# A change to a kernel

A Trainium2 kernel in raw Bass. Each change is traced through the code before it is run; then its result is given, and at the end why.

## The inputs

From the reference program:

~~~python
D_MODEL = 1024
BATCH = 1
SEQ = 128
DEPTH = 1
DEC_BATCH = 1
DEC_SEQ = 512
PAST_LEN = 128
GRID_W = 64
D_SSM = D_MODEL // 2
SSM_CH = 16
N_SSM_GROUPS = D_SSM // SSM_CH
SSM_STATE = 64
D_CONV = D_MODEL // 2
CONV_HEADS = 8
CONV_WIDTH = 3
D_MIX = D_SSM + D_CONV
D_IN = D_SSM + 3 * D_CONV
N_MOD = 6
PEER_HEADS = 8
PEER_NKEYS = 128
PEER_TOPK = 16
PEER_DQ = D_MODEL // 4
N_EXPERTS = PEER_NKEYS ** 2
TOKEN_BLOCK = 128
EPS = 1e-6
kernel_name = "hybrid_s5_shortconv_peer_diffusion_step"
~~~

The reference program's inputs, by name, type and shape:

~~~text
x_prompt: float32 [1, 128, 1024]
x_sample: float32 [1, 512, 1024]
state_ssm_re: float32 [1, 1, 2, 32, 64]
state_ssm_im: float32 [1, 1, 2, 32, 64]
c: float32 [1, 1024]
c_ctx: float32 [1024]
w_mod: float32 [1, 1024, 6144]
b_mod: float32 [1, 6144]
norm1_g: float32 [1, 1024]
norm2_g: float32 [1, 1024]
w_in: float32 [1, 1024, 2048]
lam_re: float32 [1, 2, 32, 64]
lam_im: float32 [1, 2, 32, 64]
log_dt: float32 [1, 2, 32]
b_re: float32 [1, 2, 32, 64, 16]
b_im: float32 [1, 2, 32, 64, 16]
c_re: float32 [1, 2, 32, 16, 64]
c_im: float32 [1, 2, 32, 16, 64]
d_skip: float32 [1, 512]
w_glu: float32 [1, 512, 512]
b_glu: float32 [1, 512]
conv_w: float32 [1, 3, 512]
conv_b: float32 [1, 512]
out_norm_g: float32 [1, 1024]
w_out: float32 [1, 1024, 1024]
w_query: float32 [1, 1024, 2048]
sub_keys: float32 [1, 2, 128, 128]
expert_u: float32 [1, 16384, 1024]
expert_v: float32 [1, 16384, 1024]
final_norm_g: float32 [1024]
~~~

## The kernel

This version passes the check below. Parts that the changes do not touch are left out, as marked.

~~~python
from contextlib import ExitStack
import concourse.bass as bass
from concourse import mybir
F32 = mybir.dt.float32
U32 = mybir.dt.uint32
I32 = mybir.dt.int32
ALU = mybir.AluOpType
ACT = mybir.ActivationFunctionType
AX = mybir.AxisListType
P = 128
D = 1024
KD = D // P
CTX = 128
LAT = 512
T = CTX + LAT
NBLK = T // P
# ... lines 17 to 33 left out
HEADS = 8
TOPK = 16
NKEY = 128
DQ = 256
SLOTS = 8
# ... lines 39 to 48 left out
COL_NF = COL_N2 + KD
# ... lines 50 to 53 left out
NCOL = COL_OG + KD
class Chain:
    def __init__(self, eng, sem, base=0):
        self.eng, self.sem, self.n, self.base = eng, sem, 0, base
    def __call__(self, *instructions, hold=False):
        for ins in instructions:
            self.n += 1
            ins.then_inc(self.sem, 1)
        self.eng.wait_ge(self.sem, self.n + self.base)
        if hold:
            self.eng.nop(nofuse=True)
def build(nc, xT, condT, cols, w_mod, w_u, w_tiles, w_o, ssm, bc, dskip, skT, w_query, table, y_out, st_out, kfull):
    ctx = ExitStack()
    with ctx:
        def sb(name, shape, dt=F32):
            return ctx.enter_context(nc.sbuf_tensor(name, shape, dt))
        def sem(name):
            return ctx.enter_context(nc.semaphore(name))
        bank = [ctx.enter_context(nc.psum_tensor(f"bank{i}", [P, 512], F32)) for i in range(8)]
# ... lines 73 to 77 left out
        hT = hT_r[:, :].rearrange("p (k t) -> p k t", k=KD)
        Y = hT_r[0:NCH, 0:Q * DS].rearrange("p (t c) -> p t c", t=Q)
        xt = x_r[:, :].rearrange("p (k t) -> p k t", k=KD)
# ... lines 81 to 107 left out
        rs = r2[:, 15360:15360 + T]
        rs2 = r1[:, 16384:16384 + T]
        sq = [r2[:, 16000:16000 + T], r2[:, 16640:16640 + T]]
        sq2 = [r1[:, 8192:8192 + T], r1[:, 8192 + T:8192 + 2 * T]]
        rows = r1[:, 0:SLOTS * 2 * D].rearrange("p (s x) -> p s x", s=SLOTS)
        wq = r2[:, 0:KD * 2048].rearrange("p (k m) -> p k m", k=KD)
# ... lines 114 to 121 stand in the diff
        sc2 = mx(2816, 256).rearrange("p (h n) -> p h n", h=2)
        cand = mx(3072, 256)
        cand2 = mx(3328, 256)
        eq = mx(3584, 512)
        diag = mx(4096, 512).rearrange("p (a m) -> p a m", a=4)
        m16 = mx(4608, 32).rearrange("p (h n) -> p h n", h=2)
        i12 = mx(4640, 32).rearrange("p (h n) -> p h n", h=2)
        e16 = mx(4672, 16)
        top = mx(4688, 16)
        hid = mx(4704, 32).rearrange("p (a n) -> p a n", a=2)
        gel = mx(4736, 32).rearrange("p (a n) -> p a n", a=2)
        gate = mx(4768, 32).rearrange("p (a n) -> p a n", a=2)
        g2b = mx(4800, NBLK * KD).rearrange("p (b k) -> p b k", b=NBLK)
        idf = mx(4848, TOPK)
        ident = sb("ident", [P, P])
        ones = sb("ones", [P, P])
        zeros = sb("zeros", [P, P])
        headones = sb("headones", [P, P])
        iota = sb("iota", [P, TOPK])
        colv = sb("colv", [P, NCOL])
# ... lines 142 to 153 left out
        sk = sb("sk", [P, 2, NKEY])
        eps_c = sb("eps_c", [P, 1])
        frs = sb("frs", [P, P])
        small = sb("small", [P, 4])
        i16 = sb("i16", [P, 2, TOPK], U32)
        pos = sb("pos", [P, TOPK], U32)
        ab = sb("ab", [P, TOPK, 2], U32)
        gidx = sb("gidx", [P, 2, TOPK], U32)
        def col(a, n=1):
            return colv[:, a:a + n]
# ... lines 164 to 175 left out
        row_in = [sem(f"row_in{i}") for i in range(SLOTS)]
# ... lines 177 to 198 left out
        h_ready = sem("h_ready")
# ... lines 200 to 216 left out
        y_mm = sem("y_mm")
        y_ev = sem("y_ev")
        y_gelu = sem("y_gelu")
        gt_mm = sem("gt_mm")
        gt_ev = sem("gt_ev")
        glu_sig = sem("glu_sig")
# ... lines 223 to 229 stand in the diff
        qt_ev = sem("qt_ev")
        sc_mm = sem("sc_mm")
        sc_ev = sem("sc_ev")
        cand_ready = sem("cand_ready")
        exp_done = sem("exp_done")
        topk_done = sem("topk_done")
        topk_seq = sem("topk_seq")
        h2c_mm = sem("h2c_mm")
        h2c_ready = sem("h2c_ready")
        dot_done = sem("dot_done")
        gelu_done = sem("gelu_done")
        diag_ready = sem("diag_ready")
        v_done = sem("v_done")
        peer_ev = sem("peer_ev")
        pt_mm = sem("pt_mm")
        x2_ready = sem("x2_ready")
        fsq_ready = sem("fsq_ready")
        fs_mm = sem("fs_mm")
        frt = sem("frt")
        out_ready = sem("out_ready")
        out_dma = sem("out_dma")
        fin_seq = sem("fin_seq")
# ... lines 252 to 257 left out
        MOD_LOAD_AT = [(0, 1), (2, 3), ()]
        NCONV = 3 * KS
        SQ_CONV, SQ_SSM, SQ_2 = KD, KD + KS, KD + 2 * KS
        RT_CONV, RT_SSM, RT_2 = 1, 1 + KS, 2 + KS
        XS_CONV, XS_SSM, XS_2 = KD, KD + KS, KD + KS + 1
        block = ctx.enter_context(nc.Block())
# ... lines 264 to 269 stand in the diff
            CW = MCH * P
            sp.dma_start(cond[:, :, :], condT).then_inc(ld_cond, 16)
            sp.dma_start(colv[:, :], cols).then_inc(ld_cond, 16)
            sp.dma_start(ssmv[:, :, :], ssm).then_inc(ld_ssm, 16)
            sp.dma_start(bcs, bc).then_inc(ld_ssm, 16)
            for n in range(2):
                sp.dma_start(wm[:, n, :, :], w_mod_v[:, :, n * CW:(n + 1) * CW]).then_inc(wm_in[n], 16)
            sp.dma_start(hT, xT).then_inc(ld_x, 16)
            with nc.sync.Fori(1, NM1 // 2) as i:
                for a in range(2):
                    sp.wait_ge(mod_mm, i * 2 + a - 1)
                    sp.dma_start(wm[:, a, :, :], w_mod_v[:, :, bass.ds((i * 2 + a) * CW, CW)]).then_inc(wm_in[a], 16)
            sp.dma_start(wu, w_u).then_inc(ld_wu, 16)
            sp.dma_start(sk[:, :, :], skT).then_inc(ld_sk, 16)
            for n in range(2):
                sp.dma_start(wt[:, n, :, :], w_tiles[n]).then_inc(wt_in[n], 16)
            sp.wait_ge(bpt_mm, 16)
            sp.dma_start(dsk, dskip).then_inc(ld_dsk, 16)
            sp.wait_ge(k_ev, 8)
            sp.dma_start(kfull.rearrange("(q p) x -> p q x", p=2 * GC), Ksb).then_inc(k_out, 16)
            def mod_load(i, j):
                sp.wait_ge(mod_mm, i * NM_BODY + (NM1 + j - 1))
                sp.dma_start(wm[:, j % 2, :, :],
                             w_mod_v[:, :, bass.ds((i * NM_BODY + (NM1 + j)) * CW, CW)]).then_inc(wm_in[j % 2], 16)
            with nc.sync.Fori(0, KS // 2) as i2:
                for e in range(2):
                    i = i2 * 2 + e
                    for r in range(3):
# ... lines 298 to 300 left out
                        sp.wait_ge(z_mm, i * 3 + r + 1)
                        sp.dma_start(wt[:, n % 2, :, :],
                                     w_tiles[bass.ds(i * 3 + (r + 2), 1)].rearrange("a p k m -> p (a k) m")
                                     ).then_inc(wt_in[n % 2], 16)
            sp.wait_ge(y_mm, NG // 4)
            for h in range(2):
                m = slice(4 * h, 4 * h + 4)
                sp.dma_start(wo[:, m, :, :], w_o[:, m, :, :]).then_inc(ld_wo, 16)
            sp.wait_ge(y_ev, NG // 4)
            sp.dma_start(xt, xT).then_inc(ld_x2, 16)
            sp.dma_start(st_out, fin[:, :, :]).then_inc(st_dma, 16)
            for k in range(2, 6):
                sp.dma_start(wq[:, k, :], w_query[:, k, :]).then_inc(ld_wq, 16)
            sp.wait_ge(z_mm, NCONV + KS)
            sp.wait_ge(mix_ready, KS)
            for k in (6, 7):
                sp.dma_start(wq[:, k, :], w_query[:, k, :]).then_inc(ld_wq, 16)
# ... lines 318 to 327 stand in the diff
        def _(pe):
            mm = nc.tensor.matmul
            def mod_step(turn, chunk, a):
                pe.wait_ge(wm_in[a], turn * 16 + 16)
                pe.wait_ge(mod_free, chunk + 1)
                for k in range(KD):
                    last = mm(bank[6 + a][0:2, 0:MCH * P], cond[:, k, :], wm[:, a, k, :], start=(k == 0), stop=(k == KD - 1))
                last.then_inc(mod_mm, 1)
            def mod_turn(chunk, a):
                pe.wait_ge(mod_row, chunk + 1)
                for m in range(MCH):
                    last = mm(bank[6 + a][:, MCH * P + 2 * m:MCH * P + 2 * m + 2], modrow[:, a, m * P:(m + 1) * P],
                              ident[0:2, 0:2], start=True, stop=True)
# ... lines 341 to 343 left out
            with nc.tensor.Fori(0, NM1 // 4) as i:
# ... lines 345 to 348 left out
            def add_squares(first, k, count, w, s, b0, b1):
                pe.wait_ge(sq_ready, first + k + 1)
                mm(bank[b0][:, :], w[:, :], s[(first + k) % 2][:, CTX:T], start=(k == 0), stop=(k == count - 1))
                mm(bank[b1][:, 0:CTX], w[:, :], s[(first + k) % 2][:, 0:CTX], start=(k == 0), stop=(k == count - 1)).then_inc(sq_used, 1)
            def turn_input(g):
# ... lines 354 to 358 left out
                for j in range(4):
                    src = BP[g // 8][:, j % 2, q0 + j // 2, :, :].rearrange("p s c -> p (s c)")
                    last = nc.tensor.transpose(bank[g % 2][:, j * P:(j + 1) * P], src, ident[:, :])
                last.then_inc(bpt_mm, 1)
            for k in range(KD):
                add_squares(0, k, KD, ones, sq, 4, 5)
            for g in range(8):
                turn_input(g)
            with nc.tensor.Fori(NM1 // 4, NM1 // 2) as i:
# ... lines 368 to 372 left out
            for s in range(0, Q, 2):
# ... lines 374 to 377 left out
                for k in range(KD):
                    if s == 0:
                        turn_input(8 + k)
                        pe.wait_ge(h_ready, k + 1)
# ... lines 382 to 442 left out
            for g4 in range(NG // 4):
# ... lines 444 to 446 left out
                for j in range(4):
# ... lines 448 to 452 left out
                    for r in range(2):
                        mm(out, HH[rows_a, :, r, 0, pr], CP[rows_a, r, pr, 1:Q + 1, :].rearrange("p j c -> p (j c)"),
                           start=False, stop=False)
                        last = mm(out, Hb[rows_a, :, r, pr], CP[rows_a, r, NPAIR + pr, 0:Q, :].rearrange("p j c -> p (j c)"),
# ... lines 457 to 464 left out
            for n in range(2 * KS):
# ... lines 466 to 469 left out
                for j in range(4):
                    last = nc.tensor.transpose(bank[2 + n % 2][:, j * NCH:(j + 1) * NCH],
                                               Y[:, 4 * th + j, cb_ * P:(cb_ + 1) * P], ident[0:NCH, 0:NCH])
# ... lines 473 to 479 left out
            for m in range(KS):
                add_squares(SQ_SSM, m, KS, ones, sq2, 4, 5)
            def out_part(m, first, ks):
                for k in ks:
                    mm(bank[m % 2][:, :], wo[:, m, k, :], mix[:, k, CTX:T], start=first and k == ks[0], stop=not first and k == ks[-1])
                for k in ks:
                    last = mm(bank[2 + m % 2][:, 0:CTX], wo[:, m, k, :], mix[:, k, 0:CTX],
# ... lines 487 to 494 left out
            pe.wait_ge(mix_ready, KD)
            for m in range(KD):
                if m >= 2:
                    pe.wait_ge(x1_ready, 2 * (m - 1))
                    out_part(m, True, conv_half)
                out_part(m, False, ssm_half).then_inc(z_mm, 1)
# ... lines 501 to 510 stand in the diff
                for h in range(2):
                    last = nc.tensor.transpose(bank[3][:, h * P:(h + 1) * P], q_s[:, h * P:(h + 1) * P], ident[:, :])
                last.then_inc(qt_mm, 1)
# ... lines 514 to 564 stand in the diff
            link = Chain(act, act_seq)
            act.wait_ge(ld_cond, 32)
            A(cond[:, :, :], cond[:, :, :], ACT.Silu).then_inc(silu_done, 1)
            act.wait_ge(ld_ssm, 32)
            A(sv[:, 0, :], ssmv[:, 2, :], ACT.Exp).then_inc(ssm_act, 1)
            act.wait_ge(ssm_dve, 1)
            A(sv[:, 3, :], sv[:, 1, :], ACT.Exp).then_inc(ssm_act, 1)
            act.wait_ge(ssm_dve, 2)
            A(sv[:, 6, :], sv[:, 4, :], ACT.Sin).then_inc(ssm_act, 1)
            A(sv[:, 7, :], sv[:, 5, :], ACT.Sin).then_inc(ssm_act, 1)
            act.sem_inc(mod_free, 2)
# ... lines 576 to 583 stand in the diff
            def mod_take(chunk, a):
                act.wait_ge(mod_tr, chunk + 1)
                for m in range(MCH):
                    at = chunk * MCH + m
                    last = A(modT[:, bass.ds(at, 1), :].rearrange("p a c -> p (a c)"), bank[6 + a][:, MCH * P + 2 * m:MCH * P + 2 * m + 2],
                             ACT.Identity, bias=colv[:, bass.ds(at + COL_BMOD, 1)])
                last.then_inc(mod_free, 1)
            with nc.scalar.Fori(0, NM1 // 4) as i:
# ... lines 592 to 595 left out
            def take_input(g):
                act.wait_ge(bpt_mm, g + 1)
                A(BPT[:, 2 * g:2 * g + 2, :, :].rearrange("p q r n -> p (q r n)"), bank[g % 2][:, :], ACT.Copy).then_inc(bpt_ev, 1)
            def square(src, place, s):
                if place >= 2:
                    act.wait_ge(sq_used, place - 1)
                A(s[place % 2], src, ACT.Square).then_inc(sq_ready, 1)
            def roots(used, o, b0, b1, width, xs):
# ... lines 604 to 606 left out
                A(o[:, 0:CTX], bank[b1][:, 0:CTX], ACT.Sqrt, scale=1.0 / width, bias=eps_c[:, 0:1]).then_inc(rms_act, 1)
                A(o[:, CTX:T], bank[b0][:, :], ACT.Sqrt, scale=1.0 / width, bias=eps_c[:, 0:1]).then_inc(rms_act, 1)
            def modulate(shift, k, c, lo, hi):
                return A(hT[:, k, lo:hi], hT[:, k, lo:hi], ACT.Identity, scale=gs[:, k, c:c + 1],
                         bias=modT[:, shift * KD + k, c:c + 1])
            act.wait_ge(consts, 1)
            act.wait_ge(ld_x, 16)
            for k in range(KD):
                square(hT[:, k, :], k, sq)
            roots(KD, rs, 4, 5, D, 0)
            for g in range(8):
                take_input(g)
            with nc.scalar.Fori(NM1 // 4, NM1 // 2) as i:
# ... lines 620 to 624 left out
            for k in range(KD):
                act.wait_ge(xs_ready, k + 1)
                modulate(0, k, 0, 0, CTX)
                modulate(0, k, 1, CTX, T).then_inc(h_ready, 1)
                take_input(8 + k)
            for s in range(Q):
                act.wait_ge(u_mm, s + 1)
                A(uc[:, :, s, :], bank[(s + 2) % 4][0:NCH, :].rearrange("p (g c) -> p g c", g=NG), ACT.Copy).then_inc(u_ev, 1)
            for g4 in range(NG // 4):
                act.wait_ge(ut_mm, g4 + 1)
                A(U[:, 4 * g4:4 * g4 + 4, :].rearrange("p g c -> p (g c)"), bank[2 + g4 % 2][:, 0:4 * NCH], ACT.Copy).then_inc(ut_ev, 1)
            act.wait_ge(cp_ready, 1)
            act.wait_ge(bp_ready, 2)
            for g in range(16):
                d, pr = g // 8, (g % 8) * 2
                act.wait_ge(s_mm, g + 1)
                for r in range(2):
# ... lines 642 to 644 left out
                    else:
                        A(HH[:, NCC:0:-1, r, 1, pr:pr + 2], src[:, 0:NCC, :], ACT.Copy)
                        last = A(HH[:, NCH - 1:NCC:-1, r, 1, pr:pr + 2], src[:, NCC + 1:NCH, :], ACT.Copy)
# ... lines 648 to 654 left out
            with nc.scalar.Fori(0, KS) as i:
                act.wait_ge(z_mm, i * 3 + 1)
                act.wait_ge(ch_ev, i + 1)
                A(cc_t[:, CTX:T], bank[0][:, :], ACT.Copy)
                A(cc_t[:, 0:CTX], bank[3][:, 0:CTX], ACT.Copy).then_inc(cc_ev, 1)
# ... lines 660 to 665 left out
            A(Hb[:, 0:NCC, :, :], HH[:, NCC - 1::-1, :, 1, :], ACT.Copy).then_inc(hb_ready, 1)
            A(Hb[:, NCC:NCH, :, :], HH[:, NCH - 1:NCC - 1:-1, :, 1, :], ACT.Copy).then_inc(hb_ready, 1)
# ... lines 668 to 671 left out
            for m in range(KS):
                act.wait_ge(y_ev, 2 * m + 2)
                ym = Y[:, :, m * P:(m + 1) * P]
                A(ym, ym, ACT.Gelu_apprx_tanh).then_inc(y_gelu, 1)
            for n in range(2 * KS):
                act.wait_ge(gt_mm, n + 1)
                cb_, th = n // 2, n % 2
                A(gT[:, cb_, :].rearrange("p (c t) -> p t c", t=Q)[:, 4 * th:4 * th + 4, :],
                  bank[2 + n % 2][:, 0:4 * NCH].rearrange("p (t c) -> p t c", t=4), ACT.Copy).then_inc(gt_ev, 1)
            for m in range(KS):
                act.wait_ge(z_mm, NCONV + m + 1)
                A(mix[:, m, CTX:T], bank[m % 2][:, :], ACT.Sigmoid, bias=col(COL_BGLU + m)).then_inc(glu_sig, 1)
                A(mix[:, m, 0:CTX], bank[2 + m % 2][:, 0:CTX], ACT.Sigmoid, bias=col(COL_BGLU + m)).then_inc(glu_sig, 1)
# ... lines 685 to 688 left out
            roots(SQ_SSM + KS, rs2, 4, 5, DS, 0)
            for k in range(KD):
                act.wait_ge(x1_ready, 2 * k + 2)
                square(xt[:, k, :], SQ_2 + k, sq2)
            roots(SQ_2 + KD, rs2, 4, 5, D, XS_SSM + 1)
            act.wait_ge(mod_ready, 2)
# ... lines 695 to 703 stand in the diff
            def take_qt(t):
                act.wait_ge(qt_mm, t + 1)
# ... lines 706 to 720 stand in the diff
            for k in range(KD):
# ... lines 722 to 756 stand in the diff
            link = Chain(dve, dve_seq)
            tt, ts, stt = V.tensor_tensor, V.tensor_scalar, V.scalar_tensor_tensor
            dve.wait_ge(ld_ssm, 32)
            dve.wait_ge(ssm_act, 1)
            lre, lim, dt = ssmv[:, 0, :], ssmv[:, 1, :], sv[:, 0, :]
            tt(sv[:, 1, :], lre, dt, ALU.mult).then_inc(ssm_dve, 1)
            link(tt(sv[:, 2, :], lim, dt, ALU.mult))
            link(ts(sv[:, 8, :], sv[:, 2, :], 1.0 / TWO_PI, None, ALU.mult))
            link(V.tensor_copy(kint[:, :], sv[:, 8, :]))
            link(V.tensor_copy(sv[:, 8, :], kint[:, :]))
            link(stt(sv[:, 4, :], sv[:, 8, :], -C1, sv[:, 2, :], ALU.mult, ALU.add))
            link(stt(sv[:, 4, :], sv[:, 8, :], -C2, sv[:, 4, :], ALU.mult, ALU.add))
            link(stt(sv[:, 4, :], sv[:, 8, :], -C3, sv[:, 4, :], ALU.mult, ALU.add))
            link(ts(sv[:, 5, :], sv[:, 4, :], TWO_PI / 4, None, ALU.add))
            link(ts(sv[:, 9, :], sv[:, 5, :], TWO_PI / 2, -TWO_PI, ALU.is_gt, ALU.mult))
            link(tt(sv[:, 5, :], sv[:, 5, :], sv[:, 9, :], ALU.add))
# ... lines 773 to 775 left out
            def cmul(o, a, b, t):
                link(tt(o[0], a[0], b[0], ALU.mult), tt(t, a[1], b[1], ALU.mult))
                link(tt(o[0], o[0], t, ALU.subtract))
                link(tt(o[1], a[0], b[1], ALU.mult), tt(t, a[1], b[0], ALU.mult))
                link(tt(o[1], o[1], t, ALU.add))
            link(V.memset(P9[:, 0, 0, :], 1.0), V.memset(P9[:, 0, 1, :], 0.0))
            link(tt(P9[:, 1, 0, :], sv[:, 3, :], sv[:, 7, :], ALU.mult),
                 tt(P9[:, 1, 1, :], sv[:, 3, :], sv[:, 6, :], ALU.mult))
            n = 1
            while n < Q:
                o = [P9[:, n + 1:2 * n + 1, r, :] for r in range(2)]
                x = [P9[:, n:n + 1, r, :].broadcast_to([P, n, NQ]) for r in range(2)]
# ... lines 788 to 790 left out
            link(*[V.tensor_copy(P9r[:, j, :, :], P9[:, Q - j, :, :]) for j in range(Q + 1)])
            link(V.tensor_copy(AR[:, 0, :], P9[:, Q, 0, :]), V.tensor_copy(AR[:, 1, :], P9[:, Q, 0, :]),
                 V.tensor_copy(AI[:, 1, :], P9[:, Q, 1, :]), ts(AI[:, 0, :], P9[:, Q, 1, :], -1.0, None, ALU.mult))
            V.tensor_copy(sv[:, 11, :], sv[:, 3, :]).then_inc(p9_ready, 1)
            link(ts(sv[:, 0, :], P9[:, 1, 0, :], -1.0, None, ALU.add))
            link(tt(sv[:, 1, :], lre, lre, ALU.mult), tt(sv[:, 2, :], lim, lim, ALU.mult))
            link(tt(sv[:, 1, :], sv[:, 1, :], sv[:, 2, :], ALU.add))
            link(V.reciprocal(sv[:, 2, :], sv[:, 1, :]))
            im = P9[:, 1, 1, :]
            link(tt(sv[:, 4, :], sv[:, 0, :], lre, ALU.mult), tt(sv[:, 5, :], im, lim, ALU.mult))
            link(tt(sv[:, 4, :], sv[:, 4, :], sv[:, 5, :], ALU.add))
            link(tt(sv[:, 6, :], im, lre, ALU.mult), tt(sv[:, 7, :], sv[:, 0, :], lim, ALU.mult))
            link(tt(sv[:, 6, :], sv[:, 6, :], sv[:, 7, :], ALU.subtract))
# ... lines 804 to 807 left out
            def chunk_inputs(d):
# ... lines 809 to 814 left out
                V.tensor_copy(sv[:, 9, :], sv[:, 4, :]).then_inc(bp_ready, 1)
            chunk_inputs(0)
            chunk_inputs(1)
            def gains(sc_at, g_at, turn):
                dve.wait_ge(mod_free, turn)
                g = colv[:, g_at:g_at + KD].rearrange("p (k a) -> p k a", a=1).broadcast_to([P, KD, 2])
                stt(gs[:, :, :], modT[:, sc_at * KD:(sc_at + 1) * KD, :], 1.0, g, ALU.add, ALU.mult).then_inc(mod_ready, 1)
# ... lines 822 to 827 left out
            for k in range(KD):
                tt(hT[:, k, :], hT[:, k, :], rs, ALU.mult).then_inc(xs_ready, 1)
# ... lines 830 to 832 left out
            V.tensor_copy(Bd[0:64, :, :, 0:GC], Bb[0:64, :, :, :]).then_inc(bb_ready, 1)
            V.tensor_copy(Bd[64:128, :, :, GC:2 * GC], Bb[64:128, :, :, :]).then_inc(bb_ready, 1)
            dve.wait_ge(ld_dsk, 16)
            dve.wait_ge(ut_mm, NG // 4)
            tt(uc, uc, dsk.rearrange("p (g a c) -> p g a c", g=NG, a=1).broadcast_to([NCH, NG, Q, GC]), ALU.mult).then_inc(ud_ready, 1)
# ... lines 838 to 852 left out
            with nc.vector.Fori(0, KS) as i:
# ... lines 854 to 858 left out
                tt(pr_t[:, 0:CTX], cc_t[:, 0:CTX], bank[4][:, 0:CTX], ALU.mult).then_inc(ch_ev, 1)
# ... lines 860 to 871 left out
                tt(out[:, 0:CTX], cv_t[:, 0:CTX], bank[5][:, 0:CTX], ALU.mult).then_inc(cb_ev, 1)
                dve.wait_ge(cb_ev, i + 2)
            dve.wait_ge(ud_ready, 1)
            for g4 in range(NG // 4):
# ... lines 876 to 882 left out
                if g4 in NORM_AT:
# ... lines 884 to 887 left out
                    V.tensor_copy(small[:, 2:3], eps_c[:, :]).then_inc(xs_ready, 1)
            dve.wait_ge(gt_ev, 2 * KS)
            for m in range(KS):
                dve.wait_ge(glu_sig, 2 * (m + 1))
                tt(mix[:, m, :], mix[:, m, :], gT[:, m, :], ALU.mult).then_inc(glu_ev, 1)
# ... lines 893 to 896 left out
            V.tensor_copy(small[:, 2:3], eps_c[:, :]).then_inc(xs_ready, 1)
            gains(4, COL_N2, NMT // MCH + 2)
            dve.wait_ge(ld_x2, 16)
            for m in range(KD):
                dve.wait_ge(z_mm, NCONV + KS + m + 1)
                g1 = modT[:, 2 * KD + m, :]
                stt(xt[:, m, CTX:T], bank[m % 2][:, :], g1[:, 1:2], xt[:, m, CTX:T], ALU.mult, ALU.add).then_inc(x1_ready, 1)
                stt(xt[:, m, 0:CTX], bank[2 + m % 2][:, 0:CTX], g1[:, 0:1], xt[:, m, 0:CTX], ALU.mult, ALU.add).then_inc(x1_ready, 1)
            dve.wait_ge(x1_ready, 2 * KD)
            unroot(rs2, RT_2, 0)
            tt(hT[:, :, 0:CTX], xt[:, :, 0:CTX], rs2[:, 0:CTX].rearrange("p (a t) -> p a t", a=1).broadcast_to([P, KD, CTX]),
               ALU.mult).then_inc(xs_ready, 1)
            unroot(rs2, RT_2, 1)
            for k in range(KD):
                tt(hT[:, k, CTX:T], xt[:, k, CTX:T], rs2[:, CTX:T], ALU.mult).then_inc(xs_ready, 1)
            for b in range(NBLK):
                last = V.tensor_copy(g2b[:, b, :], modT[:, 5 * KD:6 * KD, min(b, 1)])
            link(last)
            NT = 26
            def best_keys(cl, t):
                dve.wait_ge(sc_ev, t + 1)
                dve.nop(nofuse=True)
                cl(*[V.max(m16[:, h, 0:8], sc[:, h, :]) for h in range(2)], hold=True)
                cl(*[V.max_index(i16[:, h, 0:8], m16[:, h, 0:8], sc[:, h, :]) for h in range(2)],
                   *[V.match_replace(sc2[:, h, :], m16[:, h, 0:8], sc[:, h, :], NEG) for h in range(2)], hold=True)
            def next_keys(cl, t):
                cl(*[V.max(m16[:, h, 8:16], sc2[:, h, :]) for h in range(2)], hold=True)
                cl(*[V.max_index(i16[:, h, 8:16], m16[:, h, 8:16], sc2[:, h, :]) for h in range(2)])
            def best_sums(cl, t):
                c2 = cand.rearrange("p (a b) -> p a b", a=TOPK)
                cl(tt(c2, m16[:, 0, :].rearrange("p (a b) -> p a b", b=1).broadcast_to([P, TOPK, TOPK]),
                      m16[:, 1, :].rearrange("p (a b) -> p a b", a=1).broadcast_to([P, TOPK, TOPK]), ALU.add), hold=True)
                cl(V.max(top[:, 0:8], cand), hold=True)
                cl(V.max_index(pos[:, 0:8], top[:, 0:8], cand), V.match_replace(cand2, top[:, 0:8], cand, NEG), hold=True)
            def next_sums(cl, t):
                cl(V.max(top[:, 8:16], cand2), ts(small[:, 0:1], top[:, 0:1], -1.0, None, ALU.mult), hold=True)
                V.max_index(pos[:, 8:16], top[:, 8:16], cand2).then_inc(cand_ready, 1)
                dve.wait_ge(cand_ready, t + 1)
            def match_places(cl, t):
                cl(ts(ab[:, :, 0], pos[:, :], 4, None, ALU.logical_shift_right), ts(ab[:, :, 1], pos[:, :], 15, None, ALU.bitwise_and),
                   ts(i12[:, 0, :], i16[:, 0, :], float(NKEY), None, ALU.mult), V.tensor_copy(i12[:, 1, :], i16[:, 1, :]))
                cl(tt(e4, ab[:, :, :].rearrange("p k (h j) -> p k h j", j=1).broadcast_to([P, TOPK, 2, TOPK]),
                      iota[:, :].rearrange("p (k h j) -> p k h j", k=1, h=1).broadcast_to([P, TOPK, 2, TOPK]), ALU.is_equal))
            def experts_and_gates(cl, t, par):
                cl(tt(e4, e4, i12.rearrange("p (k h) j -> p k h j", k=1).broadcast_to([P, TOPK, 2, TOPK]), ALU.mult))
                cl(V.tensor_reduce(idf, eq.rearrange("p (k x) -> p k x", k=TOPK), AX.X, ALU.add))
                cl(V.tensor_copy(gidx[:, par, :], idf))
                dve.wait_ge(exp_done, t + 1)
                cl(V.reciprocal(small[:, 3:4], small[:, 1:2]))
                cl(ts(gate[:, par, :], e16, small[:, 3:4], None, ALU.mult))
                V.tensor_copy(small[:, 2:3], small[:, 3:4]).then_inc(topk_done, 1)
            def topk_stage(cl, t, par, n):
                if n < 5:
                    (best_keys, next_keys, best_sums, next_sums, match_places)[n](cl, t)
                else:
                    experts_and_gates(cl, t, par)
            e4 = eq.rearrange("p (k h j) -> p k h j", k=TOPK, h=2)
# ... lines 954 to 1000 stand in the diff
            link = Chain(pool, pool_seq)
            link(G_.memset(ident[:, :], 0.0), G_.memset(ones[:, :], 1.0), G_.memset(zeros[:, :], 0.0),
                 G_.memset(headones[:, :], 0.0), G_.memset(eps_c[:, :], EPS))
            link(G_.affine_select(out=ident[:, :], in_=ident[:, :], compare_op=ALU.not_equal, fill=1.0, base=0,
                                  pattern=[[-1, P]], channel_multiplier=1))
            link(G_.memset(headones[0:64, 0:64], 1.0), G_.memset(headones[64:128, 64:128], 1.0))
            G_.iota(iota[:, :], [[1, TOPK]], base=0, channel_multiplier=0, allow_small_or_imprecise_dtypes=True).then_inc(consts, 1)
            pool.wait_ge(p9_ready, 1)
            pool.wait_ge(ld_ssm, 32)
            for q4 in range(0, NQ, 4):
# ... lines 1011 to 1013 left out
                pw = [w[:, :, r, q].rearrange("p s (q a) -> p q s a", a=1).broadcast_to([P, 4, J, GC]) for r in range(2)]
                cv = [bcs[:, 2 + r, q, :].rearrange("p q (a c) -> p q a c", a=1).broadcast_to([P, 4, J, GC]) for r in range(2)]
                o = [CP[:, r, q, :, :] for r in range(2)]
                T_ = G_.tensor_tensor
# ... lines 1018 to 1020 left out
                link(T_(o[1], o[1], tp, ALU.add))
                link(G_.tensor_scalar(o[1], o[1], -1.0, None, ALU.mult))
            G_.memset(scan_a[:, :, :], 0.0).then_inc(cp_ready, 1)
            pool.wait_ge(s_ev, 16)
            pool.wait_ge(cp_ready, 1)
            link(G_.tensor_copy(fin[:, :, :], HHs[:, NCC, :, :]))
            link(G_.tensor_copy(HHs[:, NCC, :, :], ssmv[:, 3:5, :]), G_.memset(HHs[:, 0, :, :], 0.0))
            def step(cl, prev, cur, hold):
                cl(G_.tensor_tensor(scan_a[:, :, :], prev, AR[:, :, :], ALU.mult),
                   G_.tensor_tensor(scan_b[:, 0, :], prev[:, 1, :], AI[:, 0, :], ALU.mult),
                   G_.tensor_tensor(scan_b[:, 1, :], prev[:, 0, :], AI[:, 1, :], ALU.mult), hold=hold)
                cl(G_.tensor_tensor(scan_a[:, :, :], scan_a[:, :, :], cur, ALU.add), hold=hold)
                cl(G_.tensor_tensor(cur, scan_a[:, :, :], scan_b[:, :, :], ALU.add), hold=hold)
            def at(slot):
                return HHs[:, bass.ds(slot, 1), :, :].rearrange("p a r x -> p (a r) x")
            base, STEP_OPS = link.n, 5
            for first, steps in ((0, NCC - 1), (NCC, NCL - 1)):
                with nc.gpsimd.Fori(0, steps // 3) as i:
                    cl = Chain(pool, pool_seq, i * (3 * STEP_OPS) + base)
                    for j in range(3):
                        step(cl, at(i * 3 + (first + j)), at(i * 3 + (first + j + 1)), True)
                base += steps * STEP_OPS
            link.n = base
# ... lines 1044 to 1058 stand in the diff
    def colt(v):
        return np.asarray(v).reshape(-1, P).T
    a = {k: np.asarray(v) for k, v in i.items()}
    x = np.concatenate([a["x_prompt"][0], a["x_sample"][0]], axis=0)
    out = {"xT": x.reshape(T, KD, P).transpose(2, 1, 0)}
    out["condT"] = np.stack([a["c_ctx"], a["c"][0]]).reshape(2, KD, P).transpose(2, 1, 0)
# ... lines 1065 to 1081 left out
    dt = np.broadcast_to(a["log_dt"][0][:, :, None], (2, NG, NS))
# ... lines 1083 to 1085 left out
    out["dskip"] = np.broadcast_to(a["d_skip"][0][None], (NCH, DS))
    out["skT"] = a["sub_keys"][0].transpose(2, 0, 1)
    out["w_query"] = a["w_query"][0].reshape(KD, P, -1).transpose(1, 0, 2)
    out["table"] = np.concatenate([a["expert_u"][0], a["expert_v"][0]], axis=1)
    return {k: np.ascontiguousarray(v) for k, v in out.items()}
def kernel(**inputs):
# ... lines 1092 to 1097 left out
    args.append(nc.dram_tensor("y_out", (P, KD, T), F32, kind="ExternalOutput").ap())
# ... lines 1099 to 1102 left out
    y = np.ascontiguousarray(r["y_out"].transpose(2, 1, 0)).reshape(T, D)
    st = r["st_out"].reshape(2, NS, 2, 2, NPAIR).transpose(2, 3, 4, 0, 1).reshape(2, 1, 1, 2, NG, NS)
    return (np.ascontiguousarray(y[:CTX]).reshape(1, CTX, D), np.ascontiguousarray(y[CTX:]).reshape(1, LAT, D),
            np.ascontiguousarray(st[0]), np.ascontiguousarray(st[1]))
~~~

## The check

Each version is built for the chip and then run in the instruction-level simulator with its race detector on. The run must end, and the outputs must be finite and agree with the reference within bounds. A version can fail by a data race, a semaphore race, a deadlock, NaN or inf, wrong values, a read of memory that it has not written, or a refusal by the build. The simulator fills memory that was never written with NaN and refuses most reads of bytes that still belong to an earlier tile. The race detector takes semaphore waits and drains, with what follows from them, as order. Queue order serves between TensorE's matmuls and transposes, except in the row-tile case below; on another engine it does not order a compute instruction's write after an earlier compute instruction's read, whatever the distance. It also counts as data races, when nothing orders them, two engines on one PSUM bank and 32-partition quadrant, reads included; two matmuls from different row tiles of one tiling mode into one bank and quadrant; and two Pool instructions in which different Q7 cores both read or both write the same 16 partitions, the cores being counted from each operand's start partition. A wait on an engine's compute instruction covers its earlier compute instructions. Most reads of SBUF or PSUM bytes last written under another tensor's name are refused, padding included.

## Change 1, to the kernel above

~~~diff
--- before.py
+++ after.py
@@ -114,8 +114,7 @@
         peer = r2[:, 16384:17408]
         def mx(a, n):
             return mix_r[:, a:a + n]
-        h2Tc = mx(0, 1024).rearrange("p (k t) -> p k t", k=KD)
-        h2c = mx(1024, 1024)
+        h2c = [mx(0, 1024), mx(1024, 1024)]
         q_s = mx(2048, 256)
         qT = mx(2304, 256).rearrange("p (h t) -> p h t", h=2)
         sc = mx(2560, 256).rearrange("p (h n) -> p h n", h=2)
@@ -223,7 +222,6 @@
         glu_ev = sem("glu_ev")
         mix_ready = sem("mix_ready")
         x1_ready = sem("x1_ready")
-        h2_staged = sem("h2_staged")
         q_mm = sem("q_mm")
         q_ev = sem("q_ev")
         qt_mm = sem("qt_mm")
@@ -264,6 +262,7 @@
         NORM_AT = [1, 3, 5, 6]
         TOPK_AT = 4
         EXP_AT = TOPK_AT + 3
+        ACC = [(0, 1), (6, 7)]
         @block.sync
         def _(sp):
             w_mod_v = w_mod.rearrange("(k p) m -> p k m", p=P)
@@ -318,10 +317,10 @@
             sp.wait_ge(glu_ev, KS)
             for k in (0, 1):
                 sp.dma_start(wq[:, k, :], w_query[:, k, :]).then_inc(ld_wq, 16)
-            with nc.sync.Fori(0, NBLK) as b:
+            for b in range(NBLK):
                 sp.wait_ge(out_ready, b + 1)
-                sp.dma_start(y_out[:, :, bass.ds(b * P, P)], peer.rearrange("p (k t) -> p k t", k=KD)).then_inc(out_dma, 16)
-            sp.wait_ge(out_dma, 16 * NBLK + 16)
+                sp.dma_start(y_out[:, :, b * P:(b + 1) * P], peer.rearrange("p (k t) -> p k t", k=KD)).then_inc(out_dma, 16)
+            sp.wait_ge(out_dma, 16 * NBLK)
             sp.wait_ge(st_dma, 16)
             sp.wait_ge(k_out, 16)
         @block.tensor
@@ -501,10 +500,15 @@
                 if m >= 1:
                     add_squares(SQ_2, m - 1, KD, ones, sq2, 4, 5)
             add_squares(SQ_2, KD - 1, KD, ones, sq2, 4, 5)
-            def query(t, col0):
-                pe.wait_ge(h2_staged, t + 1)
+            def query(t):
+                blk, col0 = t // HEADS, (t % HEADS) * DQ
+                if t:
+                    pe.wait_ge(sc_ev, t)
                 for k in range(KD):
-                    last = mm(bank[2][:, 0:DQ], h2Tc[:, k, :], wq[:, k, bass.ds(col0, DQ)], start=(k == 0), stop=(k == KD - 1))
+                    if t == 0:
+                        pe.wait_ge(h_ready, KD + k + 1)
+                    last = mm(bank[2][:, 0:DQ], hT[:, k, blk * P:(blk + 1) * P], wq[:, k, col0:col0 + DQ],
+                              start=(k == 0), stop=(k == KD - 1))
                 last.then_inc(q_mm, 1)
             def query_turn(t):
                 pe.wait_ge(q_ev, t + 1)
@@ -514,51 +518,70 @@
             def scores(t):
                 pe.wait_ge(qt_ev, t + 1)
                 for h in range(2):
-                    last = mm(bank[6][:, h * P:(h + 1) * P], qT[:, h, :], sk[:, h, :], start=True, stop=True)
+                    last = mm(bank[2][:, DQ + h * P:DQ + (h + 1) * P], qT[:, h, :], sk[:, h, :], start=True, stop=True)
                 last.then_inc(sc_mm, 1)
-            def add_rows(n, k):
-                pe.wait_ge(diag_ready, n + k + 1)
+            def add_rows(G, k):
+                pe.wait_ge(diag_ready, G * TOPK + k + 1)
                 for h in range(2):
-                    last = mm(bank[h][:, :], diag[:, k % 4, :], rows[:, k % SLOTS, D + h * 512:D + (h + 1) * 512],
+                    last = mm(bank[ACC[G // HEADS % 2][h]][:, :], diag[:, k % 4, :], rows[:, k % SLOTS, D + h * 512:D + (h + 1) * 512],
                               start=False, stop=False, skip_group_check=True)
                 last.then_inc(v_done, 1)
+            def turn_hidden(b):
+                if b >= 2:
+                    pe.wait_ge(x2_ready, b - 1)
+                for k in range(KD):
+                    last = nc.tensor.transpose(bank[4 + k // 4][:, (k % 4) * P:(k % 4 + 1) * P], hT[:, k, b * P:(b + 1) * P], ident[:, :])
+                last.then_inc(h2c_mm, 1)
+            def clear(b):
+                if b >= 2:
+                    pe.wait_ge(peer_ev, b - 1)
+                for h in range(2):
+                    for j in range(4):
+                        mm(bank[ACC[b % 2][h]][:, j * P:(j + 1) * P], zeros[:, :], zeros[:, :], start=(j == 0), stop=False, skip_group_check=True)
+            def turn_sums(b):
+                pe.wait_ge(peer_ev, b + 1)
+                pe.wait_ge(h2c_ready, min(b + 2, NBLK))
+                for k in range(KD):
+                    last = nc.tensor.transpose(bank[4 + k // 4][:, (k % 4) * P:(k % 4 + 1) * P], peer[:, k * P:(k + 1) * P], ident[:, :])
+                last.then_inc(pt_mm, 1)
+            def final_squares(b):
+                pe.wait_ge(fsq_ready, b + 1)
+                for k in range(KD):
+                    last = mm(bank[3][:, DQ:DQ + P], ones[:, :], peer[:, k * P:(k + 1) * P], start=(k == 0), stop=(k == KD - 1))
+                last.then_inc(fs_mm, 1)
             pe.wait_ge(ld_wq, 16 * KD)
             pe.wait_ge(ld_sk, 16)
             pe.wait_ge(x1_ready, 2 * KD)
-            for k in range(KD):
-                pe.wait_ge(h_ready, KD + k + 1)
-                last = mm(bank[2][:, 0:DQ], hT[:, k, 0:P], wq[:, k, 0:DQ], start=(k == 0), stop=(k == KD - 1))
-            last.then_inc(q_mm, 1)
+            query(0)
             query_turn(0)
             scores(0)
-            with nc.tensor.Fori(0, NBLK) as b:
-                pe.wait_ge(h2_staged, b * HEADS + 1)
-                for k in range(KD):
-                    last = nc.tensor.transpose(bank[4 + k // 4][:, (k % 4) * P:(k % 4 + 1) * P], h2Tc[:, k, :], ident[:, :])
-                last.then_inc(h2c_mm, 1)
-                pe.wait_ge(peer_ev, b + 1)
-                for h in range(2):
-                    for j in range(4):
-                        mm(bank[h][:, j * P:(j + 1) * P], zeros[:, :], zeros[:, :], start=(j == 0), stop=False, skip_group_check=True)
-                with nc.tensor.Fori(0, HEADS // 2) as hp:
-                    for e in range(2):
-                        G = b * HEADS + hp * 2 + e
-                        t = G + 1
-                        query(t, (t % HEADS) * DQ)
-                        add_rows(G * TOPK, 0)
+            turn_hidden(0)
+            clear(0)
+            for G in range(NBLK * HEADS):
+                b, head = G // HEADS, G % HEADS
+                t = G + 1
+                ahead = t < NBLK * HEADS
+                for k in range(TOPK):
+                    if k == 0 and ahead:
+                        if t == HEADS:
+                            pe.wait_ge(h_ready, 3 * KD)
+                        query(t)
+                    add_rows(G, k)
+                    if k == 0 and ahead:
                         query_turn(t)
-                        add_rows(G * TOPK, 1)
+                    if k == 1 and ahead:
                         scores(t)
-                        for k in range(2, TOPK):
-                            add_rows(G * TOPK, k)
-                pe.wait_ge(peer_ev, b + 2)
-                for k in range(KD):
-                    last = nc.tensor.transpose(bank[4 + k // 4][:, (k % 4) * P:(k % 4 + 1) * P], peer[:, k * P:(k + 1) * P], ident[:, :])
-                last.then_inc(pt_mm, 1)
-                pe.wait_ge(fsq_ready, b + 1)
-                for k in range(KD):
-                    last = mm(bank[7][:, 0:P], ones[:, :], peer[:, k * P:(k + 1) * P], start=(k == 0), stop=(k == KD - 1))
-                last.then_inc(fs_mm, 1)
+                    if head == 0 and b and k == 5:
+                        turn_sums(b - 1)
+                    if head == 1 and b and k == 3:
+                        final_squares(b - 1)
+                    if head == HEADS - 1 and b < NBLK - 1:
+                        if k == 4:
+                            turn_hidden(b + 1)
+                        if k == 10:
+                            clear(b + 1)
+            turn_sums(NBLK - 1)
+            final_squares(NBLK - 1)
         @block.scalar
         def _(act):
             A = nc.scalar.activation
@@ -576,8 +599,6 @@
             act.sem_inc(cc_ev, 1)
             act.sem_inc(ch_ev, 1)
             act.sem_inc(cb_ev, 1)
-            act.sem_inc(peer_ev, 1)
-            act.sem_inc(out_dma, 16)
             def mod_rows(chunk, a):
                 act.wait_ge(mod_mm, chunk + 1)
                 A(modrow[:, a, :], bank[6 + a][0:2, 0:MCH * P], ACT.Copy).then_inc(mod_row, 1)
@@ -695,9 +716,6 @@
             act.wait_ge(xs_ready, XS_2 + 1)
             for k in range(KD):
                 modulate(3, k, 0, 0, CTX).then_inc(h_ready, 1)
-            def stage(t, blk):
-                act.wait_ge(q_mm, t)
-                A(h2Tc[:, :, :], hT[:, :, bass.ds(blk * P, P)], ACT.Copy).then_inc(h2_staged, 1)
             def take_q(t):
                 act.wait_ge(q_mm, t + 1)
                 A(q_s, bank[2][:, 0:DQ], ACT.Copy).then_inc(q_ev, 1)
@@ -706,15 +724,13 @@
                 A(qT.rearrange("p h t -> p (h t)"), bank[3][:, 0:DQ], ACT.Copy).then_inc(qt_ev, 1)
             def take_scores(t):
                 act.wait_ge(sc_mm, t + 1)
-                A(sc.rearrange("p h t -> p (h t)"), bank[6][:, 0:DQ], ACT.Copy).then_inc(sc_ev, 1)
+                A(sc.rearrange("p h t -> p (h t)"), bank[2][:, DQ:2 * DQ], ACT.Copy).then_inc(sc_ev, 1)
             def exps(t):
                 act.wait_ge(cand_ready, t + 1)
                 A(e16, top, ACT.Exp, bias=small[:, 0:1], accum_out=small[:, 1:2]).then_inc(exp_done, 1)
             def gelu(G, par, k):
                 act.wait_ge(dot_done, G * TOPK + (k + 1))
                 A(gel[:, par, k:k + 1], hid[:, par, k:k + 1], ACT.Gelu_apprx_tanh).then_inc(gelu_done, 1)
-            act.wait_ge(h_ready, 2 * KD)
-            A(h2Tc[:, :, :], hT[:, :, 0:P], ACT.Copy).then_inc(h2_staged, 1)
             take_q(0)
             take_qt(0)
             take_scores(0)
@@ -722,35 +738,49 @@
                 act.wait_ge(xs_ready, XS_2 + 1 + k + 1)
                 modulate(3, k, 1, CTX, T).then_inc(h_ready, 1)
             exps(0)
-            act.wait_ge(h_ready, 3 * KD)
-            with nc.scalar.Fori(0, NBLK) as b:
+            def take_hidden(b):
                 act.wait_ge(h2c_mm, b + 1)
-                A(h2c[:, 0:512], bank[4][:, :], ACT.Copy)
-                A(h2c[:, 512:1024], bank[5][:, :], ACT.Copy).then_inc(h2c_ready, 1)
-                with nc.scalar.Fori(0, HEADS // 2) as hp:
-                    for e in range(2):
-                        G = b * HEADS + hp * 2 + e
-                        t = G + 1
-                        stage(t, (t // HEADS) % NBLK)
-                        gelu(G, e, 0)
-                        take_q(t)
-                        gelu(G, e, 1)
-                        take_qt(t)
-                        gelu(G, e, 2)
-                        take_scores(t)
-                        for k in range(3, EXP_AT):
-                            gelu(G, e, k)
-                        exps(t)
-                        for k in range(EXP_AT, TOPK):
-                            gelu(G, e, k)
-                act.wait_ge(v_done, b * (HEADS * TOPK) + (HEADS * TOPK + SLOTS))
-                act.wait_ge(out_dma, b * 16 + 16)
-                A(peer[:, 0:512], bank[0][:, :], ACT.Copy)
-                A(peer[:, 512:1024], bank[1][:, :], ACT.Copy).then_inc(peer_ev, 1)
+                A(h2c[b % 2][:, 0:512], bank[4][:, :], ACT.Copy)
+                A(h2c[b % 2][:, 512:1024], bank[5][:, :], ACT.Copy).then_inc(h2c_ready, 1)
+            def take_sums(b):
+                act.wait_ge(v_done, (b + 1) * HEADS * TOPK + SLOTS)
+                if b:
+                    act.wait_ge(out_dma, b * 16)
+                A(peer[:, 0:512], bank[ACC[b % 2][0]][:, :], ACT.Copy)
+                A(peer[:, 512:1024], bank[ACC[b % 2][1]][:, :], ACT.Copy).then_inc(peer_ev, 1)
+            def final_square(b):
                 act.wait_ge(x2_ready, b + 1)
-                A(peer.rearrange("p (k t) -> p k t", k=KD), xt[:, :, bass.ds(b * P, P)], ACT.Square).then_inc(fsq_ready, 1)
+                A(peer.rearrange("p (k t) -> p k t", k=KD), xt[:, :, b * P:(b + 1) * P], ACT.Square).then_inc(fsq_ready, 1)
+            def final_root(b):
                 act.wait_ge(fs_mm, b + 1)
-                A(frs[:, :], bank[7][:, 0:P], ACT.Sqrt, scale=1.0 / D, bias=eps_c[:, 0:1]).then_inc(frt, 1)
+                A(frs[:, :], bank[3][:, DQ:DQ + P], ACT.Sqrt, scale=1.0 / D, bias=eps_c[:, 0:1]).then_inc(frt, 1)
+            take_hidden(0)
+            for G in range(NBLK * HEADS):
+                b, head = G // HEADS, G % HEADS
+                e, t = G % 2, G + 1
+                for k in range(TOPK):
+                    gelu(G, e, k)
+                    if t < NBLK * HEADS:
+                        if k == 0:
+                            take_q(t)
+                        if k == 1:
+                            take_qt(t)
+                        if k == 2:
+                            take_scores(t)
+                        if k == EXP_AT - 1:
+                            exps(t)
+                    if head == 0 and b and k == 3:
+                        take_sums(b - 1)
+                    if head == 1 and b:
+                        if k == 0:
+                            final_square(b - 1)
+                        if k == 9:
+                            final_root(b - 1)
+                    if head == HEADS - 1 and b < NBLK - 1 and k == 8:
+                        take_hidden(b + 1)
+            take_sums(NBLK - 1)
+            final_square(NBLK - 1)
+            final_root(NBLK - 1)
         @block.vector
         def _(dve):
             V = nc.vector
@@ -954,47 +984,52 @@
             def dot(G, par, k):
                 s = k % SLOTS
                 dve.wait_ge(row_in[s], G * 32 + (k // SLOTS + 1) * 16)
-                V.tensor_tensor_reduce(rows[:, s, 0:D], rows[:, s, 0:D], h2c, 1.0, 0.0, ALU.mult, ALU.add,
+                V.tensor_tensor_reduce(rows[:, s, 0:D], rows[:, s, 0:D], h2c[G // HEADS % 2], 1.0, 0.0, ALU.mult, ALU.add,
                                        hid[:, par, k:k + 1]).then_inc(dot_done, 1)
             def make_diag(G, par, k):
                 dve.wait_ge(gelu_done, G * TOPK + (k + 1))
                 dve.wait_ge(v_done, G * TOPK + (k + SLOTS - 3))
                 ts(diag[:, k % 4, :], ident[:, :], gel[:, par, k:k + 1], gate[:, par, k:k + 1], ALU.mult, ALU.mult).then_inc(diag_ready, 1)
+            pk = peer.rearrange("p (k t) -> p k t", k=KD)
+            nf = colv[:, COL_NF:COL_NF + KD].rearrange("p (k a) -> p k a", a=1).broadcast_to([P, KD, P])
+            def final_add(b):
+                fl = Chain(dve, fin_seq, b * 4)
+                xb = xt[:, :, b * P:(b + 1) * P]
+                dve.wait_ge(pt_mm, b + 1)
+                fl(*[tt(pk[:, 4 * h:4 * h + 4, :], bank[4 + h][:, :].rearrange("p (k t) -> p k t", k=4),
+                        g2b[:, b, 4 * h:4 * h + 4].rearrange("p (k c) -> p k c", c=1).broadcast_to([P, 4, P]), ALU.mult) for h in range(2)])
+                tt(xb, xb, pk, ALU.add).then_inc(x2_ready, 1)
+            def final_norm(b):
+                fl = Chain(dve, fin_seq, b * 4 + 2)
+                xb = xt[:, :, b * P:(b + 1) * P]
+                dve.wait_ge(frt, b + 1)
+                fl(V.reciprocal(frs[:, :], frs[:, :]))
+                fl(tt(pk, xb, frs[:, :].rearrange("p (a t) -> p a t", a=1).broadcast_to([P, KD, P]), ALU.mult))
+                tt(pk, pk, nf, ALU.mult).then_inc(out_ready, 1)
             cl = Chain(dve, topk_seq)
             for n in range(6):
                 topk_stage(cl, 0, 0, n)
             assert cl.n == NT, cl.n
-            with nc.vector.Fori(0, NBLK) as b:
-                dve.wait_ge(h2c_ready, b + 1)
-                dve.nop(nofuse=True)
-                with nc.vector.Fori(0, HEADS // 2) as hp:
-                    for e in range(2):
-                        G = b * HEADS + hp * 2 + e
-                        t = G + 1
-                        cl = Chain(dve, topk_seq, t * NT)
-                        for k in range(TOPK):
-                            if TOPK_AT <= k < TOPK_AT + 6:
-                                topk_stage(cl, t, 1 - e, k - TOPK_AT)
-                            dot(G, e, k)
-                            if k:
-                                make_diag(G, e, k - 1)
-                        make_diag(G, e, TOPK - 1)
-                fl = Chain(dve, fin_seq, b * 6)
-                pk = peer.rearrange("p (k t) -> p k t", k=KD)
-                xb = xt[:, :, bass.ds(b * P, P)]
-                dve.wait_ge(pt_mm, b + 1)
-                for h in range(2):
-                    g2 = g2b[:, bass.ds(b, 1), 4 * h:4 * h + 4].rearrange("p a (k c) -> p (a k) c", c=1).broadcast_to([P, 4, P])
-                    last = tt(pk[:, 4 * h:4 * h + 4, :], bank[4 + h][:, :].rearrange("p (k t) -> p k t", k=4), g2, ALU.mult)
-                    fl(last)
-                tt(xb, xb, pk, ALU.add).then_inc(x2_ready, 1)
-                dve.wait_ge(frt, b + 1)
-                fl(V.reciprocal(frs[:, :], frs[:, :]))
-                fl(tt(pk, xb, frs[:, :].rearrange("p (a t) -> p a t", a=1).broadcast_to([P, KD, P]), ALU.mult))
-                while fl.n < 6:
-                    fl(V.tensor_copy(small[:, 2:3], eps_c[:, :]))
-                nf = colv[:, COL_NF:COL_NF + KD].rearrange("p (k a) -> p k a", a=1).broadcast_to([P, KD, P])
-                tt(pk, pk, nf, ALU.mult).then_inc(out_ready, 1)
+            for G in range(NBLK * HEADS):
+                b, head = G // HEADS, G % HEADS
+                e, t = G % 2, G + 1
+                cl = Chain(dve, topk_seq, t * NT)
+                if head == 0:
+                    dve.wait_ge(h2c_ready, b + 1)
+                    dve.nop(nofuse=True)
+                for k in range(TOPK):
+                    if t < NBLK * HEADS and TOPK_AT <= k < TOPK_AT + 6:
+                        topk_stage(cl, t, 1 - e, k - TOPK_AT)
+                    dot(G, e, k)
+                    if k:
+                        make_diag(G, e, k - 1)
+                    if head == 0 and b and k == 11:
+                        final_add(b - 1)
+                    if head == 1 and b and k == 12:
+                        final_norm(b - 1)
+                make_diag(G, e, TOPK - 1)
+            final_add(NBLK - 1)
+            final_norm(NBLK - 1)
         @block.gpsimd
         def _(pool):
             G_ = nc.gpsimd
@@ -1044,15 +1079,14 @@
             step(link, HHs[:, NCC - 1, :, :], fin[:, :, :], False)
             G_.memset(scan_a[:, :, :], 0.0).then_inc(scan_seq, 1)
             pool.sem_inc(v_done, SLOTS)
-            with nc.gpsimd.Fori(0, NBLK * HEADS // 2) as g2:
-                for e in range(2):
-                    G = g2 * 2 + e
-                    pool.wait_ge(topk_done, G + 1)
-                    for k in range(TOPK):
-                        pool.wait_ge(v_done, G * TOPK + (k + 1))
-                        pool.nop(nofuse=True)
-                        G_.indirect_dma_start(rows[:, k % SLOTS, :], None, table,
-                                              bass.IndirectOffsetOnAxis(gidx[:, e, k:k + 1], 0)).then_inc(row_in[k % SLOTS], 16)
+            for G in range(NBLK * HEADS):
+                e = G % 2
+                pool.wait_ge(topk_done, G + 1)
+                for k in range(TOPK):
+                    pool.wait_ge(v_done, G * TOPK + (k + 1))
+                    pool.nop(nofuse=True)
+                    G_.indirect_dma_start(rows[:, k % SLOTS, :], None, table,
+                                          bass.IndirectOffsetOnAxis(gidx[:, e, k:k + 1], 0)).then_inc(row_in[k % SLOTS], 16)
     return nc
 def _layout(i):
     import numpy as np
~~~

### Trace

1. The diff, hunk by hunk.
- mx: `h2Tc` goes; `h2c` becomes two 1024-column buffers.
- Semaphore `h2_staged` goes; `ACC = [(0, 1), (6, 7)]` is added.
- SP: the output loop is static; the last wait on `out_dma` is for 80.
- PE: `query` reads `hT` directly; scores move to bank 2 columns 256:512; final squares move to bank 3 columns 256:384; row sums alternate between banks 0/1 and 6/7. Block ends become `turn_hidden`, `clear`, `turn_sums` and `final_squares`, placed inside later heads.
- ACT: the priming of `peer_ev` and `out_dma` goes, as does `stage`; the loop over G = 0..39 is static, with `take_hidden`, `take_sums`, `final_square` and `final_root`.
- DVE: `final_add` and `final_norm` are placed at head 0 k=11 and head 1 k=12; `fin_seq` counts 4 per block.
- Pool: the same gather loop, unrolled.

2. Buffers. `h2c[0]` takes mx 0:1024 and `h2c[1]` takes 1024:2048; `q_s` starts at 2048, so there is no overlap. `h2c[1]` is first written by `take_hidden(1)` and DVE first reads it at G=8, after `h2c_ready >= 2`. Rewriting: `take_hidden(b+1)` at head 7, k=8 follows `gelu`, which waits on `dot_done` of block b. That covers the block b-1 dots, the last readers of that buffer.

3. `hT` in place of the staged copy. Does PE read it too early? `query(0)` waits `h_ready` 9..16, the context modulations. t=1..7 use block 0. t=8, issued in G=7, first executes `pe.wait_ge(h_ready, 3 * KD)`, which is 24, the whole count (8+8+8). `turn_hidden(1)` comes later in G=7, at k=4. No printed line writes `hT` after that.

4. Bank 2. `query(t)` writes 0:256, `take_q` reads it, `scores(t)` writes 256:512 and `take_scores` reads it. `scores(t)` waits `qt_ev >= t+1`, which is later on ACT than `take_q(t)`. `query(t)` waits `sc_ev >= t`, the read of scores t-1. Between `query` and `query_turn`, PE touches only the ACC banks. The `start=True` of the scores clears bits of the bank while the query group is already complete, so no sum is lost. For t=0, `x1_ready >= 16` closes the older DVE reads.

5. Bank 3. For t=G+1, `query_turn(t)` writes 0:256 and ACT reads it before `scores(t)` can run at k=1. `final_squares(b-1)` at head 1, k=3 is therefore behind that ACT read. `final_root` reads bank 3 at k=9. Can the next `query_turn` collide? It waits `q_ev` for the following t, and ACT issues that `take_q` after `final_root`; the wait covers it. The group in 256:384 has no transpose between its eight matmuls.

6. Banks 4 and 5. `turn_hidden(0)` follows `h_ready` 16, set after ACT's roots. For b=1 it follows `q_ev` waits that cover `take_hidden(0)`. At G=8, `turn_sums(0)` waits `peer_ev >= 1` and `h2c_ready >= 2`, so `take_hidden(1)` has read the banks. `final_add(0)` reads them on DVE, and `turn_hidden(2)` waits `x2_ready >= 1`. In the middle, `turn_sums(2)` waits `h2c_ready >= 4`, blocks 0 to 3. Last: `turn_sums(3)` waits 5. `turn_sums(4)` also waits 5, which does not name the DVE read by `final_add(3)`. Its `peer_ev >= 5` comes from `take_sums(4)`, issued after `final_square(3)`, which waited `x2_ready >= 4`; that orders it.

7. Sums. `clear(0)` is behind `x1_ready`. `clear(1)` puts zeros in banks 6/7 at G=7, k=10; their printed earlier readers, `mod_rows` and `mod_take`, are ahead of `h_ready` on ACT. The unprinted uses of these banks cannot be checked. `clear(2)` waits `peer_ev >= 1`, so banks 0/1 have been read; `clear(4)` waits 3. `start=(j == 0)` clears the whole bank's bits and the next three pieces overwrite, so every column starts at zero. `take_sums(0)` waits `v_done >= 128+8`: the 8 comes from Pool's `sem_inc`, the 128 from PE. Block 1 accumulates in the other pair.

8. `peer`. Without priming, `take_sums(0)` has no DMA wait and needs none. `take_sums(1)` waits `out_dma >= 16`; `take_sums(4)` waits 64. Order within a block: ACT writes, PE turns after `peer_ev`, DVE writes after `pt_mm`, ACT squares after `x2_ready`, PE reads after `fsq_ready`, DVE writes after `frt`, SP reads after `out_ready`. Each write has the previous reader behind it. Only one output DMA is in flight, so the shared `out_dma` is unambiguous.

9. `fin_seq`. `final_add(b)` waits 4b+2, `final_norm(b)` waits 4b+3 and 4b+4. For b=0 that is 2, 3, 4; for b=1, 6, 7, 8; for b=4, 18, 19, 20. The add into `xb` is outside the chain, yet `final_norm` reads `xb`: `frt` follows `fs_mm`, `fsq_ready` and `x2_ready`, so that same-engine read is ordered. The `frs` rewrite by `final_root(b)` is behind DVE's `x2_ready` b+1, issued after `final_norm(b-1)`.

10. Progress within one G. PE issues `query(t)`, `add_rows(0)`, `query_turn`, `add_rows(1)`, `scores`. ACT does `gelu(0)`, `take_q`, `gelu(1)`, `take_qt`, `gelu(2)`, `take_scores`. DVE makes diag 0 at k=1 and diag 1 at k=2, neither needing scores; `best_keys` waits for scores only at k=4. `cand_ready` is produced at k=7 before `dot(7)`; ACT waits for it after `gelu(6)`. `make_diag(6)` needs just `gelu(6)`. `exp_done` is wanted at k=9. No cycle.

11. Progress across blocks, G=8: ACT `take_sums(0)` after `gelu(3)` needs the rows of G=7, all issued. PE `turn_sums(0)` after row 5 needs it. DVE can run ahead only to where `make_diag(10)` needs `add_rows(6)`, and PE reaches that once ACT has finished. `final_add(0)` at k=11 then gets `pt_mm`. G=9: ACT squares at k=0, PE at k=3, ACT root at k=9, DVE at k=12. G=15: `turn_hidden(2)` at k=4 precedes `take_hidden(2)` at k=8. The tail runs in the same producer order on all engines.

12. Does a dropped final topk starve anything? `topk_done` reaches 40 from t=0..39 and Pool waits at most 40. `topk_seq` bases are t*26, with t=0 giving 26. The last `query` is t=39 because of `ahead`. Slot counts `row_in` are 32 per G, unchanged. Pool waits G*16+k+1 against the offset 8, meaning the row eight back is consumed.

13. `gidx` and `gate` parity. In G, DVE writes parity 1-e. The gathers of G-1 that read it have all been waited on through `row_in`; the DVE reads of `gate` in G-1 lie before the `topk_seq` waits of G. ACT rewriting `sc`, `gel` or `e16` is behind `dot_done`. Operands: the `g2b[:, b, 4*h:4*h+4]` view gives [128,4,128], matching the bank view; every matmul output stays within one bank, and Pool touches no PSUM.

14. Weighing: no fault appears. The riskiest new access is the PE write of banks 4/5 by `turn_sums` and `turn_hidden`, closed by `pe.wait_ge(x2_ready, b - 1)` and the `peer_ev`/`h2c_ready` pair. Bank 3 sharing is closed by `qt_ev` and `q_ev`. The remaining doubt is unprinted use of banks 6/7. The forecast is a pass.

Verdict before the run: it passes the check (chance of passing: 88 in 100).

### Result

The version passed the check. It also gave the right result on a Trainium2 chip.

## Why change 1 passed

A near version failed with a data race:

~~~text
PsumBankConflict: PSUM bank conflict (core 0): PE WRITE(bank2) and the earlier Activation READ(bank2) both use PSUM bank 2, partitions 0-31, and nothing orders them: the earlier instruction is Activation instruction #260 and engine PE is only synchronized with Activation instructions through #259.
Prior Instruction I-4797 : ACT Activation wait:S[sc_mm]>=1 out=[dt.float32@mix_r_set+2560:[[5120, 128], [1, 256]]] in=[dt.float32@bank2_set+256:[[512, 128], [1, 256]], 0, 1, 0] func=ActivationFunctionType.Copy  update:S[sc_ev]++1
[cut]
~~~

From that version to this one:

~~~diff
--- before.py
+++ after.py
@@ -503,4 +503,6 @@
             def query(t):
                 blk, col0 = t // HEADS, (t % HEADS) * DQ
+                if t:
+                    pe.wait_ge(sc_ev, t)
                 for k in range(KD):
                     if t == 0:
~~~

The easiest break is bank 2. The change puts the scores in `bank[2][:, DQ + h * P:...]`, while `query` still writes columns 0:256. Disjoint columns do not help: the Trainium skill says two engines on one bank and 32-partition quadrant at once collide, reads included.

Before the change, scores used bank 6, and `h2_staged` held back each later query. Its `stage(t, ...)` followed `take_scores(t - 1)` on ACT. With staging gone, `pe.wait_ge(sc_ev, t)` supplies the order: `query(t)` starts only after `take_scores(t - 1)` has finished reading.

The near version differs by just that wait and its `if t:`. Its message names Activation #260: wait `sc_mm>=1`, input bank2 offset 256, output mix_r offset 2560, update `sc_ev`. That is `take_scores(0)`. PE knew of ACT only through #259, likely `take_qt(0)`, whose `qt_ev` `scores(0)` waits for. The PE write is likely in `query(1)`: `turn_hidden(0)` and `clear(0)`, issued between, use banks 4/5 and 0/1. With the line, `query(1)` waits `sc_ev >= 1`, exactly #260's increment. The near version on a chip: not run.

The trace in hindsight. The forecast was right. Step 4 decided it: `query(t)` waits `sc_ev >= t`, the read of scores t-1, the very pair in the near version's message. One detail of step 10 is too strong: `make_diag(6)` does not need just `gelu(6)`, since it also waits `v_done >= G*16 + 11`, which is `add_rows(G, 2)` after Pool's offset of 8. That adds no cycle, because PE issues this row after `scores(t)`, which waits only for `take_qt(t)`. The recounts hold: `h_ready` 24, `v_done` 136, `fin_seq` 18, 19, 20 for the last block, and the `make_diag(10)` need for `add_rows(6)`. Step 7 left open the unprinted users of banks 6/7; the pass settles that the checker finds no conflict there. Step 14 named banks 4/5 as the riskiest, though its own step 4 had already closed bank 2.

To carry over. When a change moves a result into another column range of a PSUM bank already in use and deletes a staging copy, list every reader of that whole bank on other engines. Find the wait that puts each read before the next PE write, since the deleted staging semaphore may have been the only one.
